# A change to a kernel

A Trainium2 kernel in Tile. Each change is traced through the code before it is run; then its result is given, and at the end why.

## The inputs

From the reference program:

~~~python
D_MODEL = 2048
BATCH = 1
SEQ = 1024
DEPTH = 1
DEC_BATCH = 1
DEC_SEQ = 64
PAST_LEN = 256
CHUNK = 64
N_META = 16
D_CONV_BR = 1024
CONV_A_W = 3
N_HEADS = 8
HEAD_DIM = 128
D_DELTA = N_HEADS * HEAD_DIM
D_QKV = 3 * D_DELTA
CONV_QKV_W = 4
D_MIX = D_CONV_BR + D_DELTA
PROJ_SIZES = (D_CONV_BR, D_CONV_BR, D_CONV_BR, D_CONV_BR, D_QKV, D_DELTA, N_HEADS, N_HEADS)
D_PROJ = sum(PROJ_SIZES)
PROJ_CUTS = [int(c) for c in np.cumsum(PROJ_SIZES)[:-1]]
EPS = 1e-6
kernel_name = "hymba_conv_gdn_stream_step"
_drawn_inputs = setup_inputs
def setup_inputs(seed: int = 0) -> dict:
    key = jax.random.key(seed)
    ks = jax.random.split(key, 16)
    f32 = jnp.float32
    nrm = jax.random.normal
    x_prompt = nrm(ks[0], (BATCH, SEQ, D_MODEL), f32)
    x_sample = nrm(ks[1], (DEC_BATCH, DEC_SEQ, D_MODEL), f32)
    state_conv_a = nrm(ks[2], (DEPTH, DEC_BATCH, CONV_A_W - 1, D_CONV_BR), f32)
    state_conv_qkv = nrm(ks[3], (DEPTH, DEC_BATCH, CONV_QKV_W - 1, D_QKV), f32)
    state_delta = 0.1 * nrm(ks[4], (DEPTH, DEC_BATCH, N_HEADS, HEAD_DIM, HEAD_DIM), f32)
    meta_tokens = nrm(ks[5], (N_META, D_MODEL), f32)
    norm_w = 1.0 + 0.02 * nrm(ks[6], (DEPTH, D_MODEL), f32)
    w_in = nrm(ks[7], (DEPTH, D_MODEL, D_PROJ), f32) * (D_MODEL ** -0.5)
    conv_a_w = nrm(ks[8], (DEPTH, CONV_A_W, D_CONV_BR), f32) * (CONV_A_W ** -0.5)
    conv_qkv_w = nrm(ks[9], (DEPTH, CONV_QKV_W, D_QKV), f32) * (CONV_QKV_W ** -0.5)
    a_log = jnp.log(jax.random.uniform(ks[10], (DEPTH, N_HEADS), f32, 1.0, 16.0))
    dt0 = jnp.exp(jax.random.uniform(ks[11], (DEPTH, N_HEADS), f32, math.log(1e-3), math.log(1e-1)))
    dt_bias = dt0 + jnp.log(-jnp.expm1(-dt0))
    o_norm_w = 1.0 + 0.02 * nrm(ks[12], (DEPTH, HEAD_DIM), f32)
    w_out = nrm(ks[13], (DEPTH, D_MIX, D_MODEL), f32) * (D_MIX ** -0.5)
    final_norm_w = 1.0 + 0.02 * nrm(ks[14], (D_MODEL,), f32)
    return {"x_prompt": x_prompt, "x_sample": x_sample,
            "state_conv_a": state_conv_a, "state_conv_qkv": state_conv_qkv, "state_delta": state_delta,
            "meta_tokens": meta_tokens, "norm_w": norm_w, "w_in": w_in, "conv_a_w": conv_a_w,
            "conv_qkv_w": conv_qkv_w, "a_log": a_log, "dt_bias": dt_bias, "o_norm_w": o_norm_w,
            "w_out": w_out, "final_norm_w": final_norm_w}
def setup_inputs(seed=0):
    import zlib
    import numpy as np
    out = dict(_drawn_inputs(seed))
    spreads = {}
    factors = {}
    for name, (base, spread) in spreads.items():
        noise = np.random.default_rng([zlib.crc32(name.encode()), seed]).standard_normal(out[name].shape)
        drawn = base * np.exp(spread * noise) if base else spread * noise
        out[name] = __import__('jax').numpy.asarray(drawn.astype(out[name].dtype))
    for name, factor in factors.items():
        out[name] = (out[name] * factor).astype(out[name].dtype)
    return out
~~~

## The kernel

This version passes the check below. Parts that the changes do not touch are left out, as marked.

~~~python
from collections import deque
from contextlib import ExitStack
import concourse.bass as bass
import concourse.tile as tile
from concourse import mybir
from concourse._compat import with_exitstack
F32 = mybir.dt.float32
F32R = mybir.dt.float32r
BF16 = mybir.dt.bfloat16
I32 = mybir.dt.int32
AF = mybir.ActivationFunctionType
ALU = mybir.AluOpType
PSUM = bass.MemoryType.PSUM
DRAM = bass.MemoryType.DRAM
P = 128
D = 2048
NK = D // P
NM = 16
NS = 64
NP_ = 1024
NH = 8
NCH = 9
NG = 3 * NH
EPS = 1e-6
BIG = 1e4
PIECES = ((0, 336), (336, 384), (720, 384))
PW = 384
KQ, QQ, VQ, ZQ = 0, 1, 2, 3
AB, AC, AX, AZ = 0, 1, 2, 3
# ... lines 30 to 33 left out
K_CW, K_CA, K_SQ, K_SA, K_NW, K_OW, K_AL, K_DT = 0, 96, 120, 192, 208, 224, 225, 233
NKP = 241
class Timed:
    def __init__(self, eng, clk, key, fixed, per):
        self._e, self._c, self._k, self._f, self._p = eng, clk, key, fixed, per
    def __getattr__(self, name):
        fn = getattr(self._e, name)
        def call(out, *a, **k):
            n = 1
            for d in out.shape[1:]:
                n *= d
            c = self._c
            c[self._k] = max(c[self._k], c["pe"]) + self._f + n * self._p
            return fn(out, *a, **k)
        return call
@with_exitstack
def hymba_kernel(ctx: ExitStack, tc: tile.TileContext, hT, x_prompt, x_sample, w_in, w_ba, w_out, cst1, cst2, par,
# ... lines 51 to 53 left out
    V = Timed(nc.vector, clk, "dve", 0.09, 0.00104)
    S = Timed(nc.scalar, clk, "act", 0.2, 0.00083)
    G, T, Q = nc.gpsimd, nc.tensor, nc.sync
    def mm(out, lhsT, rhs, start, stop):
        n = 1
        for d in rhs.shape[1:]:
            n *= d
        if lhsT.dtype == F32R:
            clk["pe"] += max(n / 2400 + 0.003, 0.107)
        else:
            clk["pe"] += 4 * max(n, lhsT.shape[1]) / 2400
        T.matmul(out, lhsT, rhs, start=start, stop=stop)
    def tr(out, in_, idn):
        clk["pe"] += 0.105
        T.transpose(out, in_, idn)
    dram = ctx.enter_context(tc.tile_pool(name="dram", bufs=1, space=DRAM))
    scr = [[[dram.tile([P, PW], F32, tag=f"s{h}{w}{p}", name=f"scr{h}{w}{p}") for p in range(3)] for w in range(4)]
           for h in range(NH)]
    yscr = [[dram.tile([P, PW], F32, tag=f"y{t}{p}", name=f"yscr{t}{p}") for p in range(3)] for t in range(16)]
    gscr = dram.tile([NH * NCH, P], F32, tag="gscr", name="gscr")
    e_in, e_out = ([dram.tile([1, 61952], F32, tag=f"{n}{i}", name=f"{n}{i}") for i in range(6)]
                   for n in ("e_in", "e_out"))
    knd, atd, qsd = ([dram.tile([P, 3, P], F32, tag=f"{n}{i}", name=f"{n}{i}") for i in range(NG)]
                     for n in ("knd", "atd", "qsd"))
    btd = [dram.tile([64, 3, 64], F32, tag=f"btd{i}", name=f"btd{i}") for i in range(NG)]
    kmd = [dram.tile([P, P], F32, tag=f"kmd{i}", name=f"kmd{i}") for i in range(NH)]
    def strided(t, dims):
        return bass.AP(t.tensor, t.offset, dims)
    def whole(t):
        return strided(t, [[416, P], [4448, 3], [1, P]])
    def blocks(t):
        return strided(t, [[4448, 12], [416, 32], [1, 32]])
    cpool = ctx.enter_context(tc.tile_pool(name="cpool", bufs=1))
    big = ctx.enter_context(tc.tile_pool(name="big", bufs=4))
    wpool = ctx.enter_context(tc.tile_pool(name="wpool", bufs=2))
    pj = ctx.enter_context(tc.tile_pool(name="pj", bufs=4, space=PSUM))
    mix = ctx.enter_context(ExitStack())
    cv = mix.enter_context(tc.tile_pool(name="cv", bufs=2))
    def const(shape, name, dt=F32):
        return cpool.tile(shape, dt, tag=name, name=name)
# ... lines 94 to 110 left out
    def rsqrt(y, t, v):
        V.tensor_scalar(t.bitcast(I32), v.bitcast(I32), 1, None, ALU.logical_shift_right)
        V.tensor_scalar(y.bitcast(I32), t.bitcast(I32), -1, 0x5F3759DF, ALU.mult, ALU.add)
        for _ in range(3):
            V.tensor_tensor(t, y, y, ALU.mult)
            V.scalar_tensor_tensor(t, t, -0.5, v, ALU.mult, ALU.mult)
            V.scalar_tensor_tensor(y, t, 1.5, y, ALU.add, ALU.mult)
    def rsqrt_of(pool, v, n, tag):
        y = pool.tile([P, n], F32, tag=tag + "y", name=tag + "y")
        t = pool.tile([P, n], F32, tag=tag + "t", name=tag + "t")
        rsqrt(y, t, v)
        return y
    big0 = big.tile([P, NK, 672], F32R, tag="big0", name="x0", bufs=1)
    xh, xl = [big0[:, :, 0:336]], [big0[:, :, 336:672]]
    raws = [big.tile([P, NK, PW], F32, tag="big", name=f"raw{p}") for p in (0, 1)]
    def x_tiles(p):
        for o, name in ((xh, "xh"), (xl, "xl")):
            o.append(big.tile([P, NK, PW], F32R, tag="big", name=f"{name}{p}"))
    x_tiles(1)
    convs = deque()
    gens = []
    done = set()
    state, scales, inv_done, pool_free = {}, {}, {}, [0.0]
    running = {}
    def step(it):
        try:
            d = next(it[1])
        except StopIteration:
            return False
        it[0] = max(clk.values()) + (d or 0.0)
        return True
    def pump():
        moved = True
        while moved:
            moved = False
            for k in list(running):
                if running[k][0] <= clk["pe"]:
                    moved = True
                    if not step(running[k]):
                        del running[k]
        while convs and clk["dve"] - clk["pe"] < 0.7:
            if not step(convs[0]):
                convs.popleft()
    def flush_convs():
        while convs:
            if not step(convs[0]):
                convs.popleft()
    class Weights:
        def __init__(self, specs, shape, *places):
            self.specs, self.shape, self.places = specs, shape, places
            self.bufs = [sum(p[2][i] for p in places) for i in range(2)]
            self.ahead = self.bufs[1]
            self.i = self.n_load = self.n_split = 0
            self.raw, self.out = deque(), deque()
        def room(self, i, kind, dt=F32R):
            pool, tag, bufs = self.places[i % len(self.places)]
            return pool.tile(self.shape, dt, tag=tag + kind, name="w" + kind, bufs=bufs[kind != "r"])
        def load(self):
            wr = self.room(self.n_load, "r", F32)
            Q.dma_start(wr, self.specs[self.n_load])
            self.raw.append(wr)
            self.n_load += 1
        def split(self):
            while self.n_load < min(self.n_split + self.bufs[0], len(self.specs)):
                self.load()
            wr = self.raw.popleft()
            wh = self.room(self.n_split, "h")
            S.copy(wh, wr)
            wl = self.room(self.n_split, "l")
            V.tensor_tensor(wl, wr, wh.bitcast(F32), ALU.subtract)
            self.out.append((wh, wl))
            self.n_split += 1
        def get(self):
            while self.n_split < min(self.i + self.ahead, len(self.specs)):
                self.split()
            self.i += 1
            return self.out.popleft()
    halo = {}
    def keep(w, src, i=0):
        t = cv.tile([P, 3], F32, tag=f"halo{w}{i}", name="halo", bufs=1)
        halo[w, i] = t[:, :src.shape[1]]
        V.tensor_copy(halo[w, i], src)
    def cvt(name, tag="raw"):
        return cv.tile([P, 387 if tag == "raw" else PW], F32, tag=tag, name=name,
                       bufs={"raw": 3, "acc": 2, "ac": 3}[tag])
    def taps(out, raw, n, w, width):
        V.tensor_scalar(out[:, :n], raw[:, 0:n], w[:, 0:1], None, ALU.mult)
        V.scalar_tensor_tensor(out[:, :n], raw[:, 1:1 + n], w[:, 1:2], out[:, :n], ALU.mult, ALU.add)
        yield
        for j in range(2, width):
            V.scalar_tensor_tensor(out[:, :n], raw[:, j:j + n], w[:, j:j + 1], out[:, :n], ALU.mult, ALU.add)
    def z_tile(h, p, ps):
        t = cvt("th")
        if p == 0:
            zr = cvt("zr")
            V.tensor_tensor(zr[:, :320], ps[:, 16:336], rs0[:, 16:336], ALU.mult)
            S.activation(t[:, :320], zr[:, :320], AF.Tanh, scale=0.5)
            yield
            o = cvt("zo", "acc")
            V.scalar_tensor_tensor(o[:, 0:64], t[:, 0:64], 1.0, zr[:, 0:64], ALU.add, ALU.mult)
            V.scalar_tensor_tensor(o[:, P:PW], t[:, 64:320], 1.0, zr[:, 64:320], ALU.add, ALU.mult)
            V.memset(o[:, 64:P], 0.0)
        else:
            o = cvt("zo", "acc")
            S.activation(t[:, :PW], ps[:, :PW], AF.Tanh, scale=0.5)
            V.scalar_tensor_tensor(o, t[:, :PW], 1.0, ps[:, :PW], ALU.add, ALU.mult)
            yield
        Q.dma_start(scr[h][ZQ][p], o)
        done.add((ZQ, h, p))
    def b_tile(h, w, p, ps):
        t24 = {QQ: 0, KQ: 8, VQ: 16}[w] + h
        raw = cvt("raw")
        if p == 0:
            n = 339
            m0 = 12 if w == QQ else 0
            V.tensor_tensor(raw[:, 86:342], ps[:, 80:336], rs0[:, 80:336], ALU.mult)
            V.tensor_tensor(raw[:, 3:67], ps[:, 16:80], rs0[:, 16:80], ALU.mult)
            V.tensor_tensor(raw[:, 70 + m0:86], ps[:, m0:16], rs0[:, m0:16], ALU.mult)
            V.tensor_copy(raw[:, 0:3], pk[:, K_SQ + 3 * t24:K_SQ + 3 * t24 + 3])
            V.memset(raw[:, 67:70 + m0], 0.0)
            V.tensor_copy(st_q[:, t24, 0, :], raw[:, 64:67])
            keep(w, raw[:, 339:342], h % 2)
        else:
            n = PW
            S.copy(raw[:, 3:387], ps[:, :PW])
            V.tensor_copy(raw[:, 0:3], halo[w, h % 2])
            if p == 2:
                V.tensor_copy(st_q[:, t24, 1, :], raw[:, 384:387])
            else:
                keep(w, raw[:, 384:387], h % 2)
        yield
        acc = cvt("acc", "acc")
        yield from taps(acc, raw, n, pk[:, K_CW + 4 * t24:K_CW + 4 * t24 + 4], 4)
        S.activation(raw[:, :n], acc[:, :n], AF.Tanh, scale=0.5)
        yield
        if p == 0:
            o = cvt("co", "acc")
            for d, s, m in ((0, 0, 64), (64, 67, 16), (P, 83, 256)):
                V.scalar_tensor_tensor(o[:, d:d + m], raw[:, s:s + m], 1.0, acc[:, s:s + m], ALU.add, ALU.mult)
            V.memset(o[:, 80:P], 0.0)
        else:
            o = acc
            V.scalar_tensor_tensor(o, raw[:, :PW], 1.0, acc, ALU.add, ALU.mult)
        Q.dma_start(scr[h][w][p], o)
        done.add((w, h, p))
    apc = {}
    def a_tile(j, w, p, ps):
        if w == AC:
            cs = cvt("cs", "ac")
            if p == 0:
                V.tensor_tensor(cs[:, 0:322], ps[:, 14:336], rs0[:, 14:336], ALU.mult)
            else:
                S.copy(cs, ps[:, :PW])
            apc[p] = cs
        elif w == AX:
            cs = apc[p]
            u = cvt("u")
            if p == 0:
                n = 322
                t = cvt("xt", "acc")
                V.tensor_tensor(t[:, 0:322], ps[:, 14:336], rs0[:, 14:336], ALU.mult)
                V.tensor_copy(u[:, 0:2], pk[:, K_SA + 2 * j:K_SA + 2 * j + 2])
                V.tensor_tensor(u[:, 2:66], t[:, 2:66], cs[:, 2:66], ALU.mult)
                V.tensor_tensor(u[:, 66:68], t[:, 0:2], cs[:, 0:2], ALU.mult)
                V.tensor_tensor(u[:, 68:324], t[:, 66:322], cs[:, 66:322], ALU.mult)
                V.tensor_copy(st_a[:, j, 0, :], u[:, 64:66])
                keep("a", u[:, 322:324], j % 2)
            else:
                n = PW
                V.tensor_tensor(u[:, 2:386], ps[:, :PW], cs, ALU.mult)
                V.tensor_copy(u[:, 0:2], halo["a", j % 2])
                if p == 2:
                    V.tensor_copy(st_a[:, j, 1, :], u[:, 384:386])
                else:
                    keep("a", u[:, 384:386], j % 2)
            yield
            yield from taps(cs, u, n, cah[:, 3 * j:3 * j + 3], 3)
        elif w == AZ:
            acc = apc[p]
            zr = cvt("za")
            if p == 0:
                V.tensor_tensor(zr[:, 0:320], ps[:, 16:336], rs0[:, 16:336], ALU.mult)
                yield
                t = cvt("th", "acc")
                S.activation(t[:, 0:320], zr[:, 0:320], AF.Tanh, scale=0.5)
                V.scalar_tensor_tensor(zr[:, 0:320], t[:, 0:320], 1.0, zr[:, 0:320], ALU.add, ALU.mult)
                V.tensor_tensor(acc[:, 0:64], zr[:, 0:64], acc[:, 0:64], ALU.mult)
                V.tensor_tensor(acc[:, 66:322], zr[:, 64:320], acc[:, 66:322], ALU.mult)
            else:
                S.activation(zr[:, :PW], ps[:, :PW], AF.Tanh, scale=0.5)
                V.scalar_tensor_tensor(zr[:, :PW], zr[:, :PW], 1.0, ps[:, :PW], ALU.add, ALU.mult)
                yield
                V.tensor_tensor(acc, zr[:, :PW], acc, ALU.mult)
        else:
            acc = apc.pop(p)
            y = cvt("ya", "raw")
            m = 320 if p == 0 else PW
            if p == 0:
                V.tensor_tensor(y[:, :m], ps[:, 16:336], rs0[:, 16:336], ALU.mult)
                yield
                V.tensor_tensor(y[:, :64], y[:, :64], acc[:, :64], ALU.mult)
                V.tensor_tensor(y[:, 64:m], y[:, 64:m], acc[:, 66:322], ALU.mult)
            else:
                V.tensor_tensor(y[:, :m], ps[:, :PW], acc, ALU.mult)
                yield
            Q.dma_start(yscr[j][p][:, :m], y[:, :m])
            done.add(("y", j, p))
        yield
    def post(kind, i, w, p, ps):
        if kind == "a":
            g = a_tile(i, w, p, ps)
        elif w == ZQ:
            g = z_tile(i, p, ps)
        else:
            g = b_tile(i, w, p, ps)
        it = [0.0, g]
        if step(it):
            convs.append(it)
    TILE0 = {("a", AB): 0, ("a", AC): 8, ("a", AX): 16, ("a", AZ): 24,
             ("b", QQ): 32, ("b", KQ): 40, ("b", VQ): 48, ("b", ZQ): 56}
    SKIP = {("a", AB): 16, ("a", AC): 14, ("a", AX): 14, ("a", AZ): 16,
            ("b", QQ): 12, ("b", KQ): 0, ("b", VQ): 0, ("b", ZQ): 16}
    ALLP = (0, 1, 2)
    AORD = (AC, AX, AZ, AB)
    jobs = [("a", j, w, (p,)) for p in ALLP for j in (0, 1) for w in AORD]
    NFIRST = len(jobs) // 3
# ... lines 337 to 341 left out
    YORD = [k for k in range(NK) if k not in (7, 15)] + [15, 7]
    stream = [None]
    def project(js, first=lambda k: None):
        ps = {}
        for j in js:
            for p in j[3]:
                ps[j[:3] + (p,)] = pj.tile([P, 512], F32, tag="pj", name=f"pj{p}")
# ... lines 349 to 362 left out
    def project_all(n):
        for _ in range(n):
            for key, ps in project([jobs.pop(0)]).items():
                post(*key, ps)
    with ExitStack() as pro:
        xs = pro.enter_context(tc.tile_pool(name="xs", bufs=1))
        pp = pro.enter_context(tc.tile_pool(name="pp", bufs=1, space=PSUM))
        one = xs.tile([P, P], F32, tag="one", name="one")
        V.memset(one, 1.0)
        W = stream[0] = Weights(chunks[:12 * NFIRST], [P, 4, P], (wpool, "w", (2, 2)), (xs, "p", (2, 2)))
        def x_load(o, p, k, n):
            a, m = PIECES[p]
            Q.dma_start(o[:, :, :m], hT[:, k:k + n, a:a + m])
        def x_pair(p, i):
            n = PIECES[p][1]
            if p < 2:
                return raws[p][:, 2 * i:2 * i + 2, :n]
            t = xs.tile([P, 2, PW], F32, tag="xr", name="xr", bufs=3)
            x_load(t, p, 2 * i, 2)
            return t
        def x_square(t, acc, i, eng):
            n = t.shape[2]
            d = acc if i == 0 else xs.tile([P, 2, PW], F32, tag="sq", name="sq", bufs=2)
            if eng is S:
                S.activation(d[:, :, :n], t, AF.Square)
            else:
                eng.tensor_tensor(d[:, :, :n], t, t, ALU.mult)
            if i:
                G.tensor_tensor(acc[:, :, :n], acc[:, :, :n], d[:, :, :n], ALU.add)
        def x_rstd(p, acc, out):
            n = PIECES[p][1]
            ps = pp.tile([P, 512], F32, tag="pp", name="ssx")
# ... lines 395 to 399 left out
            v = xs.tile([P, 3], F32, tag="v", name="v")
# ... lines 401 to 405 left out
            dg = xs.tile([P, 3, P], F32, tag="dg", name="dg")
# ... lines 407 to 409 left out
            ps = pp.tile([P, 512], F32, tag="pp", name="rsx")
# ... lines 411 to 414 left out
        def x_split(p, i, t):
            for j in range(2):
                k, n = 2 * i + j, t.shape[2]
                w = pk[:, K_NW + k:K_NW + k + 1]
                S.activation(xh[p][:, k, :n], t[:, j], AF.Copy, scale=w)
                V.scalar_tensor_tensor(xl[p][:, k, :n], t[:, j], w, xh[p][:, k, :n].bitcast(F32), ALU.mult,
                                       ALU.subtract)
        def x_later(p):
            acc = xs.tile([P, 2, PW], F32, tag="acc", name="sqa")
            ahead = deque()
            for i in range(NK):
# ... lines 426 to 432 left out
                if i == 8:
                    yield X_LAG[1]
                    rsb = xs.tile([P, PW], F32, tag="rsb", name="rsb")
# ... lines 436 to 442 left out
        X_LAG = (0.1, 2.6, 0.0, 3.4, 0.0, 1.8)
# ... lines 444 to 450 left out
        acc = xs.tile([P, 2, PW], F32, tag="acc", name="sqa")
        split = set()
        def first(kc):
            if kc in split:
                return
            split.add(kc)
            for i in (kc // 2, kc // 2 + 1):
                if i < 3:
                    x_square(x_pair(0, i), acc, i, G)
                x_split(0, i, x_pair(0, i))
        W.ahead = 1
        held = project([jobs.pop(0), jobs.pop(0)], first)
# ... lines 463 to 471 left out
        def posts(kc):
            if kc == 4:
                for key, ps in held.items():
                    post(*key, ps)
# ... lines 476 to 486 left out
    with ExitStack() as pro:
        xs = pro.enter_context(tc.tile_pool(name="gate", bufs=1))
        pp = pro.enter_context(tc.tile_pool(name="pg", bufs=2, space=PSUM))
        wb = xs.tile([P, NK, 16], F32, tag="wb", name="wb")
        Q.dma_start(wb, w_ba)
        project_all(1)
        wbs = xs.tile([P, NK, 32], F32R, tag="wbs", name="wbs")
        S.copy(wbs[:, :, 0:16], wb)
        V.tensor_tensor(wbs[:, :, 16:32], wb, wbs[:, :, 0:16].bitcast(F32), ALU.subtract)
        lg = xs.tile([32, NCH * P], F32, tag="lg", name="lg")
        V.memset(lg[:, 80:P], 0.0)
        for p in range(3):
            a, n = PIECES[p]
            ps = pj.tile([P, 512], F32, tag="pj", name="pjb")
            for k in range(NK):
                mm(ps[:32, :n], wbs[:, k, :], xh[p][:, k, :n], k == 0, False)
                mm(ps[:32, :n], wbs[:, k, :], xl[p][:, k, :n], False, k == NK - 1)
                pump()
            if p == 0:
                for d, s, m in ((0, 16, 64), (64, 0, 16), (P, 80, 256)):
                    V.tensor_tensor(lg[:, d:d + m], ps[:32, s:s + m], rs0[:32, s:s + m], ALU.mult)
            else:
                V.tensor_copy(lg[:, p * PW:(p + 1) * PW], ps[:32, :n])
        def gate():
            tl = xs.tile([P, NCH, 32], F32, tag="tl", name="tl")
            for c in range(NCH):
                tp = pp.tile([P, P], F32, tag="pp", name="tp")
                tr(tp[:, :32], lg[:, c * P:(c + 1) * P], ident[:32, :32])
                V.tensor_copy(tl[:, c, :], tp[:, :32])
                yield 0.0
            def t72(name):
                return xs.tile([P, NH, NCH], F32, tag=name, name=name)
            lb, la = t72("lb"), t72("la")
            for o, c0 in ((lb, 0), (la, 8)):
                V.tensor_tensor(o, tl[:, :, c0:c0 + 8].rearrange("p c h -> p h c"),
                                tl[:, :, 16 + c0:24 + c0].rearrange("p c h -> p h c"), ALU.add)
            th = t72("th")
            S.activation(th, lb, AF.Tanh, scale=0.5)
            V.tensor_scalar(hb, th, 0.25, 0.25, ALU.mult, ALU.add)
            V.tensor_scalar(nb, th, -0.5, -0.5, ALU.mult, ALU.add)
            V.tensor_tensor(la, la, pk[:, K_DT:K_DT + 8, None].to_broadcast([P, NH, NCH]), ALU.add)
            ab = t72("ab")
            S.activation(ab, la, AF.Abs)
            S.activation(ab, ab, AF.Exp, scale=-1.0)
            yield 0.3
            den, s1, s2, po = t72("den"), t72("s1"), t72("s2"), t72("po")
            V.tensor_scalar(den, ab, 2.0, None, ALU.add)
            V.reciprocal(den, den)
            V.tensor_tensor(s1, ab, den, ALU.mult)
            V.tensor_tensor(s2, s1, s1, ALU.mult)
            V.tensor_scalar(po, s2, 2.0 / 19, None, ALU.mult)
            yield 0.3
            for m in range(17, 1, -2):
                V.scalar_tensor_tensor(po, po, 2.0 / m, s2, ALU.add, ALU.mult)
            yield 0.5
            V.scalar_tensor_tensor(po, po, 2.0, s1, ALU.add, ALU.mult)
            V.scalar_tensor_tensor(po, la, 0.0, po, ALU.max, ALU.add)
            ea = xs.tile([P, 8], F32, tag="ea", name="ea")
            S.activation(ea, pk[:, K_AL:K_AL + 8], AF.Exp)
            V.tensor_scalar(ea, ea, -1.0, None, ALU.mult)
            g = t72("g")
            V.tensor_tensor(g, po, ea[:, :, None].to_broadcast([P, NH, NCH]), ALU.mult)
            c2 = xs.tile([P, NC2], F32, tag="c2", name="c2")
            Q.dma_start(c2, cst2)
            yield 2.8
            def summed(col, c0, c1):
                o = pp.tile([P, NH, NCH], F32, tag="pp", name="sm")
                mm(o[:, :, c0:c1], c2[:, col:col + P], g[:, :, c0:c1], True, True)
                return o[:, :, c0:c1]
            V.tensor_copy(gc[:, :, 0:1], summed(C_TRI0, 0, 1))
            V.tensor_copy(gc[:, :, 1:], summed(C_TRI, 1, NCH))
            gl, glm = t72("gl"), xs.tile([P, NH, 1], F32, tag="glm", name="glm")
            V.tensor_copy(gl[:, :, 0:1], summed(C_ONES, 0, 1))
            V.tensor_copy(glm, summed(C_ONEM, 0, 1))
            V.tensor_copy(gl[:, :, 1:], summed(C_ONE, 1, NCH))
            yield 0.3
            tp = pp.tile([P, P], F32, tag="pp", name="tp")
            tr(tp[:72, :], gc.rearrange("p h c -> p (h c)"), ident)
            gr = xs.tile([72, P], F32, tag="gr", name="gr")
            V.tensor_copy(gr, tp[:72, :])
            Q.dma_start(gscr, gr)
            yield 0.3
            S.activation(egl, gl, AF.Exp)
            V.tensor_copy(egs, egl[:, :, 0])
            eg = t72("eg")
            S.activation(eg, gc, AF.Exp)
            V.tensor_tensor(nbeg, eg, nb, ALU.mult)
            V.tensor_tensor(gl, gl, gc, ALU.subtract)
            V.tensor_scalar(gl, gl, 0.0, None, ALU.min)
            S.activation(kds, gl, AF.Exp)
            yield 0.3
            V.tensor_scalar(kds[:, :, 0], kds[:, :, 0], cst[:, C_RS:C_RS + 1], None, ALU.mult)
            V.tensor_tensor(glm, glm, gc[:, :, 0:1], ALU.subtract)
            V.tensor_scalar(glm, glm, 0.0, None, ALU.min)
            S.activation(kdm, glm[:, :, 0], AF.Exp)
            V.tensor_scalar(kdm, kdm, cst[:, C_RM:C_RM + 1], None, ALU.mult)
        running["gate"] = [0.0, gate()]
        project_all(1)
        while running:
            clk["pe"] += 0.5
            pump()
    done.add("gate")
    net = ExitStack()
    dn = net.enter_context(tc.tile_pool(name="dn", bufs=1))
    pd = net.enter_context(tc.tile_pool(name="pd", bufs=3, space=PSUM))
    po_ = net.enter_context(tc.tile_pool(name="po", bufs=1, space=PSUM))
    def tmp(name, tag, bufs, shape=(P, 3, P)):
        return dn.tile(list(shape), F32, tag=tag, name=name, bufs=bufs)
    def psd(name):
        return pd.tile([P, 4, P], F32, tag="pd", name=name)
    b32 = dn.tile([P, 3, P], F32, tag="b32", name="b32")
    b64 = dn.tile([P, 3, P], F32, tag="b64", name="b64")
    V.memset(b32, 0.0)
    V.memset(b64, 0.0)
    for e in e_out:
        Q.dma_start(whole(e), b32)
    def part(t, r, c, n):
        return bass.AP(t.tensor, t.offset + 416 * r + c, [[416, n], [4448, 3], [1, n]])
    def dn_front(h, p):
        f = 3 * h + p
        kq = tmp("kq", "kq", 1, (P, 3, 2, P))
        for i, w in ((0, KQ), (1, QQ)):
            Q.dma_start(kq[:, :, i, :], scr[h][w][p].rearrange("p (c t) -> p c t", t=P))
        gr = tmp("gr", "gr", 1)
        r0 = h * NCH + 3 * p
        Q.dma_start(gr, gscr[None, r0:r0 + 3, :].to_broadcast([P, 3, P]))
        yield 2.1
        c3 = slice(3 * p, 3 * p + 3)
        ss = dn.tile([P, 6], F32, tag="ss", name="ss", bufs=2)
        jk = dn.tile([P, P], BF16, tag="jk", name="jk")
        pq_ = psd("psq")
        for c in range(3):
            tr(pq_[:, c, :], kq[:, c, 1, :], ident)
        for c in range(3):
            S.activation(jk, pq_[:, c, :], AF.Square, accum_out=ss[:, 3 + c:4 + c])
        yield 0.0
        pk_ = psd("psk")
        for c in range(3):
            tr(pk_[:, c, :], kq[:, c, 0, :], ident)
        for c in range(3):
            S.activation(jk, pk_[:, c, :], AF.Square, accum_out=ss[:, c:c + 1])
        V.tensor_scalar(ss, ss, 4 * EPS, None, ALU.add)
        rq = rsqrt_of(dn, ss, 6, "rq")
        cq = scales[f] = dn.tile([P, 12], F32, tag="cq", name="cq", bufs=6)
        V.tensor_scalar(cq[:, 0:3], rq[:, 3:6], float(P) ** -0.5, None, ALU.mult)
        V.tensor_tensor(cq[:, 3:6], hb[:, h, c3], rq[:, 0:3], ALU.mult)
        V.tensor_tensor(rq[:, 3:6], rq[:, 0:3], rq[:, 0:3], ALU.mult)
        V.tensor_tensor(cq[:, 6:9], nbeg[:, h, c3], rq[:, 3:6], ALU.mult)
        V.tensor_tensor(cq[:, 9:12], nb[:, h, c3], rq[:, 3:6], ALU.mult)
        kn = tmp("kn", "kn", 1)
        V.tensor_tensor(kn, pk_[:, 0:3, :], kds[:, h, c3, None].to_broadcast([P, 3, P]), ALU.mult)
        Q.dma_start(knd[f], kn)
        if p == 0:
            km = dn.tile([P, P], F32, tag="km", name="km")
            V.tensor_scalar(km, pk_[:, 0, :], kdm[:, h:h + 1], None, ALU.mult)
            Q.dma_start(kmd[h], km)
        yield 0.0
        bm = tmp("bm", "bm", 1)
        for c in range(3):
            cc = 3 * p + c
            V.scalar_tensor_tensor(bm[:, c, :], gr[:, c, :], gc[:, h, cc:cc + 1], cst[:, C_MS:C_MS + P], ALU.subtract,
                                   ALU.max)
        S.activation(bm, bm, AF.Exp, scale=-1.0)
        at = tmp("at", "at", 1)
        for c in range(3):
            cc = 3 * p + c
            V.scalar_tensor_tensor(at[:, c, :], gr[:, c, :], gc[:, h, cc:cc + 1], cst[:, C_MT:C_MT + P], ALU.subtract,
                                   ALU.min)
        S.activation(at, at, AF.Exp)
        S.activation(gr, gr, AF.Exp)
        if p == 0:
            V.memset(bm[64:P, 0, 0:64], 0.0)
            V.memset(at[0:64, 0, 64:P], 0.0)
        yield 0.0
        bt = tmp("bt", "bt", 1, (64, 3, 64))
        for c in range(3):
            pm = psd("psm")
            mm(pm[:, 0:2, :], kq[:, c, 0, :], kq[:, c, :, :], True, True)
            V.scalar_tensor_tensor(bm[:, c, :], pm[:, 0, :], cq[:, 9 + c:10 + c], bm[:, c, :], ALU.mult, ALU.mult)
            V.tensor_tensor(bt[:, c, :], pm[0:64, 0, 64:P], at[0:64, c, 64:P], ALU.mult)
            V.tensor_tensor(at[:, c, :], pm[:, 1, :], at[:, c, :], ALU.mult)
            yield 0.0
        V.tensor_tensor(kq[:, :, 1, :], kq[:, :, 1, :], gr, ALU.mult)
        yield 0.2
        Q.dma_start(whole(e_in[f % 6]), bm)
        Q.dma_start(btd[f], bt)
        Q.dma_start(atd[f], at)
        Q.dma_start(qsd[f], kq[:, :, 1, :])
    def inverse(g):
        eT = dn.tile([24, 32, 32], F32, tag="eT", name="eT")
        sl = [(2 * g + i) % 6 for i in range(2)]
        for i, e in enumerate(sl):
            G.dma_start(eT[12 * i:12 * i + 12], blocks(e_in[e]))
        G.memset(eT.rearrange("m a b -> m (a b)")[:, 0:1024:33], 1.0)
        tm = dn.tile([24, 240], F32, tag="tm", name="tm")
        for j in range(1, 31):
            n = 31 - j
            t = tm[:, 0:n * j].rearrange("m (i r) -> m i r", r=j)
            G.tensor_tensor(t, eT[:, j + 1:32, j:j + 1].to_broadcast([24, n, j]),
                            eT[:, j:j + 1, 0:j].to_broadcast([24, n, j]), ALU.mult)
            G.tensor_tensor(eT[:, j + 1:32, 0:j], eT[:, j + 1:32, 0:j], t, ALU.add)
        for i, e in enumerate(sl):
            G.dma_start(blocks(e_out[e]), eT[12 * i:12 * i + 12])
        pool_free[0] = inv_done[g] = max(clk["pe"] + EL[0], pool_free[0]) + EL[1]
    EL = (5.0, 40.0)
    def dn_fronts():
        for f in range(NG):
            h, p = divmod(f, 3)
            while f % 2 == 0 and f - backs[0] > 4:
                yield 1.0
            while not {(KQ, h, p), (QQ, h, p)} <= done:
                yield 1.0
            yield from dn_front(h, p)
            if f % 2:
                inverse(f // 2)
    def dn_backs():
        for f in range(NG):
            h, p = divmod(f, 3)
            while f // 2 not in inv_done or not {(VQ, h, p), (ZQ, h, p)} <= done:
                yield 1.0
            if inv_done[f // 2] > clk["pe"]:
                yield inv_done[f // 2] - max(clk.values())
            yield from dn_back(h, p)
            backs[0] += 1
    def dn_back(h, p):
# ... lines 712 to 724 left out
        if p == 0:
            km = dn.tile([P, P], F32, tag="kmb", name="km")
            Q.dma_start(km, kmd[h])
            s = dn.tile([P, P], F32, tag="s", name="s0", bufs=2)
            Q.dma_start(s, s_delta[h])
            state[h] = s
        at = tmp("at", "atb", 1)
        Q.dma_start(at, atd[f])
        Q.dma_start(kq[:, :, 1, :], qsd[f])
        yield 2.5
        ti = tmp("ti", "ti", 1)
        V.transpose(ti.rearrange("p c t -> p (c t)"), tn.rearrange("p c t -> p (c t)"))
        yield 0.3
        px = psd("psx")
        for c in range(3):
            mm(px[:, c, :], b32[:, c, :], ti[:, c, :], True, True)
        x = tmp("x", "tb", 2)
        S.copy(x, px[:, 0:3, :])
        yield 0.3
        py = psd("psy")
        for c in range(3):
            mm(py[:, c, :], tn[:, c, :], x[:, c, :], True, True)
        V.tensor_tensor(ti, ti, py[:, 0:3, :], ALU.add)
        pv = psd("psv")
        for c in range(3):
            tr(pv[:, c, :], vT[:, c, :], ident)
        vb = tmp("vb", "vb", 1)
        V.tensor_tensor(vb, pv[:, 0:3, :], cq[:, 3:6, None].to_broadcast([P, 3, P]), ALU.mult)
        zg = tmp("zg", "tb", 2)
        Q.dma_start(zg.rearrange("p c t -> p (c t)"), scr[h][ZQ][p])
        yield 0.3
        po = po_.tile([P, 4, P], F32, tag="po", name="po")
        for c in range(3):
            cc = 3 * p + c
            s = state[h]
            pr = psd("psr")
            r = dn.tile([P, P], F32, tag="u", name="r", bufs=2)
            if cc == 0:
                mm(pr[0:64, 0, :], kq[:, c, 0, 0:64], s, True, True)
                V.tensor_copy(r[64:128], vb[64:128, 0, :])
                V.scalar_tensor_tensor(r[0:64], pr[0:64, 0, :], cq[0:64, 6:7], vb[0:64, 0, :], ALU.mult, ALU.add)
            else:
                mm(pr[:, 0, :], kq[:, c, 0, :], s, True, True)
                V.scalar_tensor_tensor(r, pr[:, 0, :], cq[:, 6 + c:7 + c], vb[:, c, :], ALU.mult, ALU.add)
            yield 0.25
            pu = psd("psu")
            mm(pu[:, 0, :], ti[:, c, :], r, True, True)
            u = dn.tile([P, P], F32, tag="u1", name="u1", bufs=1)
            S.copy(u, pu[:, 0, :])
            yield 1.05
            pu = psd("psu")
            mm(pu[:, 0, :], b64[:, c, :], u, True, True)
            V.scalar_tensor_tensor(r[64:128], pu[64:128, 0, :], cq[64:128, 9 + c:10 + c], r[64:128], ALU.mult,
                                   ALU.add)
            yield 0.25
            pu = psd("psu")
            mm(pu[:, 0, :], ti[:, c, :], r, True, True)
            u = dn.tile([P, P], F32, tag="u", name="u", bufs=2)
            S.copy(u, pu[:, 0, :])
            yield 1.05
            pn = psd("psn")
            mm(pn[:, 0, :], kn[:, c, :], u, True, True)
            if cc == 0:
                mm(pn[:, 1, :], km, u, True, True)
            sn = dn.tile([P, P], F32, tag="s", name="sn", bufs=2)
            if cc == 0:
                so = dn.tile([P, P], F32, tag="u", name="so", bufs=2)
                V.scalar_tensor_tensor(so, s, egs[:, h:h + 1], pn[:, 0, :], ALU.mult, ALU.add)
                Q.dma_start(o_ds[h], so)
                S.copy(sn, pn[:, 1, :])
            else:
                V.scalar_tensor_tensor(sn, s, egl[:, h, cc:cc + 1], pn[:, 0, :], ALU.mult, ALU.add)
            mm(po[:, c, :], at[:, c, :], u, True, False)
            mm(po[:, c, :], kq[:, c, 1, :], s, False, True)
            state[h] = sn
            yield 0.2
        if p == 2:
            Q.dma_start(o_dp[h], state[h])
        ss = dn.tile([P, 3], F32, tag="so2", name="so2", bufs=2)
        jk = dn.tile([P, P], BF16, tag="jk", name="jk")
        for c in range(3):
            S.activation(jk, po[:, c, :], AF.Square, accum_out=ss[:, c:c + 1])
        V.tensor_tensor(ss, ss, cq[:, 0:3], ALU.mult)
        V.scalar_tensor_tensor(ss, ss, 1.0 / P, cq[:, 0:3], ALU.mult, ALU.mult)
        V.tensor_scalar(ss, ss, EPS, None, ALU.add)
        ro = rsqrt_of(dn, ss, 3, "ro")
        V.tensor_tensor(ro, ro, cq[:, 0:3], ALU.mult)
        on = tmp("on", "tb", 2)
        V.tensor_tensor(on, po[:, 0:3, :], ro[:, :, None].to_broadcast([P, 3, P]), ALU.mult)
        yield 3.2
        pot = psd("pot")
        for c in range(3):
            tr(pot[:, c, :], on[:, c, :], ident)
        V.scalar_tensor_tensor(zg, pot[:, 0:3, :], owh, zg, ALU.mult, ALU.mult)
        if p == 0:
            Q.dma_start(yscr[8 + h][0][:, 0:64], zg[:, 0, 0:64])
            Q.dma_start(yscr[8 + h][0][:, 64:320], zg[:, 1:3, :].rearrange("p c t -> p (c t)"))
        else:
            Q.dma_start(yscr[8 + h][p], zg.rearrange("p c t -> p (c t)"))
        done.add(("y", 8 + h, p))
    backs = [0]
    running["front"] = [0.0, dn_fronts()]
    running["back"] = [0.0, dn_backs()]
    project_all(len(jobs) - 12)
    ys, hres = {}, {}
    rows = [[(NS, x_sample, y_s) if 3 * p + t == 0 else
             (P, x_prompt[(3 * p + t - 1) * P:(3 * p + t) * P, :], y_p[(3 * p + t - 1) * P:(3 * p + t) * P, :])
             for t in range(3)] for p in range(3)]
    def y_tiles(p):
        if p == 1:
            y0, yh = None, big.tile([P, NK, PW], F32R, tag="big", name="yh1")
        else:
            y0 = big.tile([P, NK, 672], F32R, tag="big0", name=f"yh{p}", bufs=1)
            yh, yl = y0[:, :, 0:PW], y0[:, :, 256:640]
        if p:
            yl = big.tile([P, NK, PW], F32R, tag="big", name=f"yl{p}")
        ys[p] = (yh, yl, y0)
    def y_loads(p, order, room, depth):
        m = 320 if p == 0 else PW
        ahead = deque()
        for i, k in enumerate(order):
            while len(ahead) < depth and i + len(ahead) < NK:
                j = order[i + len(ahead)]
                while ("y", j, p) not in done:
                    yield 1.0
                yr = room()
                Q.dma_start(yr[:, :m], yscr[j][p][:, :m])
                ahead.append(yr)
            if i == 0:
                yield 2.5
            yr = ahead.popleft()
            yh, yl, _ = ys[p]
            if p == 0:
                S.copy(yh[:, k, 0:64], yr[:, 0:64])
                S.copy(yh[:, k, P:PW], yr[:, 64:320])
                V.tensor_tensor(yh[:, k, 64:P], yr[:, 0:64], yh[:, k, 0:64].bitcast(F32), ALU.subtract)
                V.tensor_tensor(yl[:, k, P:PW], yr[:, 64:320], yh[:, k, P:PW].bitcast(F32), ALU.subtract)
            else:
                S.copy(yh[:, k, :], yr)
                V.tensor_tensor(yl[:, k, :], yr, yh[:, k, :].bitcast(F32), ALU.subtract)
            ready[p] += 1
            yield 0.1
    ready = [0, 0, 0]
    def h_tile(p):
        hres[p] = big.tile([P, 3, D], F32, tag="big", name=f"hres{p}")
    def h_load(p, t, n):
        ns = slice(n * 512, (n + 1) * 512)
        r, src, _ = rows[p][t]
        Q.dma_start(hres[p][:r, t, ns], src[:, ns])
    def products(o, p, t, k, wh, wl, first, last):
        yh, yl = ys[p][:2]
        ts = slice(t * P, (t + 1) * P)
        mm(o, yh[:, k, ts], wh, first, False)
        if p or t:
            mm(o, yl[:, k, ts], wh, False, False)
        mm(o, yh[:, k, ts], wl, False, last)
    def block(p, n, weights, order):
        pool = pj if n % 2 else pj2
        ps = [pool.tile([P, 512], F32, tag="pj", name=f"po{t}") for t in range(3)]
        for i, k in enumerate(order):
            wh, wl = weights(i)
            for t in range(3):
                products(ps[t], p, t, k, wh, wl, i == 0, i == NK - 1)
            if i in (4, 7, 10):
                h_load(p, i // 3 - 1, n)
            pump()
        return ps
    project_all(len(jobs) - 1)
    while running:
        clk["pe"] += 0.5
        pump()
    net.close()
    ob = ctx.enter_context(tc.tile_pool(name="ob", bufs=1, side="right"))
    pj2 = ctx.enter_context(tc.tile_pool(name="pj2", bufs=4, space=PSUM))
    W = Weights([w_out[n, k] for p in range(3) for n in range(4) for k in (range(NK) if p or n else YORD)
                 if p < 2 or n < 3], [P, 512], (ob, "wo", (5, 4)))
    yroom = lambda: ob.tile([P, PW], F32, tag="yr", name="yr", bufs=3)
    y0 = [0.0, y_loads(0, YORD, yroom, 3)]
    step(y0)
    for _ in range(5):
        W.load()
    project_all(1)
    y_tiles(0)
    h_tile(0)
    def late(i):
        return W.get()
    def first_weights(i):
        while ready[0] < min(i + 2, NK):
            step(y0)
        return W.get()
    ps0 = block(0, 0, first_weights, YORD)
    flush_convs()
    Q.dma_start(o_cq, st_q)
    Q.dma_start(o_ca, st_a)
    mix.close()
    of = ctx.enter_context(tc.tile_pool(name="of", bufs=1))
    fw = of.tile([P, D], F32, tag="fw", name="fw")
    def evac(p, t, n, ps, ssq):
        ns = slice(n * 512, (n + 1) * 512)
        r, hr = rows[p][t][0], hres[p]
        if r == NS:
            sl = of.tile([NS, 512], F32, tag="sl", name="sl")
            S.copy(sl, ps[NS:P, :])
            V.tensor_tensor(hr[:NS, t, ns], ps[:NS, :], hr[:NS, t, ns], ALU.add)
            V.tensor_tensor(hr[:NS, t, ns], hr[:NS, t, ns], sl, ALU.add)
        else:
            V.tensor_tensor(hr[:, t, ns], ps, hr[:, t, ns], ALU.add)
        jk = of.tile([P, 512], BF16, tag="jk", name="jk")
        S.activation(jk[:r], hr[:r, t, ns], AF.Square, accum_out=ssq[:r, t, n:n + 1])
    def finish(p, t, ssq, spread=0):
        r, _, dst = rows[p][t]
        hr = hres[p]
        sv = of.tile([P, 1], F32, tag="sv", name="sv", bufs=2)
        if r < P:
            V.memset(sv, 1.0)
        V.tensor_reduce(sv[:r], ssq[:r, t, :], mybir.AxisListType.X, ALU.add)
        V.tensor_scalar(sv, sv, 1.0 / D, EPS, ALU.mult, ALU.add)
        ri = rsqrt_of(of, sv, 1, "rf")
        yield FIN
        for n in range(4):
            ns = slice(n * 512, (n + 1) * 512)
            o = hr[:r, t, ns]
            if n < spread:
                S.activation(o, o, AF.Copy, scale=ri[:r])
                G.tensor_tensor(o, o, fw[:r, ns], ALU.mult)
            else:
                V.scalar_tensor_tensor(o, o, ri[:r], fw[:r, ns], ALU.mult, ALU.mult)
            (nc.scalar if n % 2 else Q).dma_start(dst[:, ns], o)
            yield FIN
    FIN = 0.6
    last = []
    def after(p, ssq):
        for t in range(3):
            yield from finish(p, t, ssq)
        if p == 0:
            y_tiles(2)
            yield from y_loads(2, range(NK), yroom, 3)
        else:
            y0 = ys[2][2]
            wa = big.tile([P, 12, 512], F32R, tag="big", name="wa")
            wb = big.tile([P, 12, 512], F32R, tag="big", name="wb")
            for k in range(NK):
                wr = ob.tile([P, 512], F32, tag="wq", name="wq", bufs=2)
                Q.dma_start(wr, w_out[3, k])
                if k < 12:
                    wh, wl, v = wa[:, k, :], wb[:, k, :], wr
                else:
                    wh, wl = [y0[:, j:j + 2, 384:640] for j in (2 * (k - 12), 2 * (k - 12) + 8)]
                    v = wr.rearrange("p (a b) -> p a b", a=2)
                yield 2.5
                S.copy(wh, v)
                V.tensor_tensor(wl, v, wh.bitcast(F32), ALU.subtract)
                last.append((wh, wl))
                yield 1.0
    for p in range(3):
        ssq = of.tile([P, 3, 4], F32, tag="ssq", name="ssq", bufs=2)
        if p == 0:
            y_tiles(1)
            h_tile(1)
            running["y1"] = [0.0, y_loads(1, range(NK), yroom, 3)]
            Q.dma_start(fw, fnw[None, :].to_broadcast([P, D]))
        elif p == 2:
            h_tile(2)
        for n in range(4):
            if p == 2 and n == 3:
                while running:
                    clk["pe"] += 0.5
                    pump()
                for t in range(3):
                    h_load(p, t, n)
                for t in range(3):
                    ps = pj.tile([P, 512], F32, tag="pj", name=f"po{t}")
# ... lines 997 to 1019 left out
    same = (seg[:, None] == seg[None, :]) & (seg[:, None] < 2)
# ... lines 1021 to 1034 left out
def kernel(**inputs):
# ... lines 1036 to 1039 left out
    def cols(v, n):
        v = v.reshape(-1, n, P)
        return np.ascontiguousarray(v.transpose(2, 1, 0)).reshape(P, -1)
# ... lines 1043 to 1059 left out
    for name, v in ins.items():
        v = np.ascontiguousarray(v)
        arrays[f"in_{name}"] = v
        args.append(nc.dram_tensor(f"in_{name}", v.shape, mybir.dt.from_np(v.dtype), kind="ExternalInput").ap())
    for name, shape in outs:
        args.append(nc.dram_tensor(f"out_{name}", shape, F32, kind="ExternalOutput").ap())
    with tile.TileContext(nc) as tc:
        with tc.manual_schedule(engines={mybir.EngineType.DVE}):
            hymba_kernel(tc, *args)
    r = run_bass_kernel_spmd(nc, [arrays], core_ids=[0]).results[0]
# ... lines 1070 to 1076 left out
~~~

## The check

Each version is built for the chip and then run in the instruction-level simulator with its race detector on. The run must end, and the outputs must be finite and agree with the reference within bounds. A version can fail by a data race, a semaphore race, a deadlock, NaN or inf, wrong values, a read of memory that it has not written, or a refusal by the build. The simulator fills memory that was never written with NaN and refuses most reads of bytes that still belong to an earlier tile. Tile gives a tile its slot at its first write; tiles of one tag take their slots in the order in which the code first writes them, while other ready work may be reordered; a deadlock over slots is found when the kernel is built. The race detector takes semaphore waits and drains, with what follows from them, as order. Queue order serves between TensorE's matmuls and transposes, except in the row-tile case below; on another engine it does not order a compute instruction's write after an earlier compute instruction's read, whatever the distance. It also counts as data races, when nothing orders them, two engines on one PSUM bank and 32-partition quadrant, reads included; two matmuls from different row tiles of one tiling mode into one bank and quadrant; and two Pool instructions in which different Q7 cores both read or both write the same 16 partitions, the cores being counted from each operand's start partition. A wait on an engine's compute instruction covers its earlier compute instructions. Most reads of SBUF or PSUM bytes last written under another tensor's name are refused, padding included.

## Change 1, to the kernel above

~~~diff
--- before.py
+++ after.py
@@ -825,6 +825,8 @@
     backs = [0]
     running["front"] = [0.0, dn_fronts()]
     running["back"] = [0.0, dn_backs()]
+    spo = ExitStack()
+    spo.enter_context(tc.manual_schedule(engines={mybir.EngineType.SP}))
     project_all(len(jobs) - 12)
     ys, hres = {}, {}
     rows = [[(NS, x_sample, y_s) if 3 * p + t == 0 else
@@ -893,6 +895,7 @@
     while running:
         clk["pe"] += 0.5
         pump()
+    spo.close()
     net.close()
     ob = ctx.enter_context(tc.tile_pool(name="ob", bufs=1, side="right"))
     pj2 = ctx.enter_context(tc.tile_pool(name="pj2", bufs=4, space=PSUM))
~~~

### Trace

1. The hunks.
 - Hunk 1: after both generators enter `running`, a new `spo = ExitStack()` enters `tc.manual_schedule(engines={mybir.EngineType.SP})`, just before `project_all(len(jobs) - 12)`.
 - Hunk 2: `spo.close()` after the `while running` drain and before `net.close()`.
 - No tile, tag, bank, shape or index changes. In that span the DMAs of `Q = nc.sync` are issued in code order.

2. Is the nesting sound? `kernel` wraps everything in `manual_schedule(engines={mybir.EngineType.DVE})`; the new context opens inside it. `net`, `mix`, `dn`, `pd`, `po_` open before `spo`, and `spo` closes before `net`, so last-in-first-out order holds. Between the hunks no pool is opened; the rest is definitions and two `project_all` calls. Whether an inner context adds SP to DVE or replaces DVE is not printed, so step 8 weighs both.

3. What can a fixed SP order break? Data dependencies point backwards in the code. A cycle needs a slot: a tile whose last access is coded after the first write of the tile that reuses its slot. If no tag does that, the earliest unissued instruction in the code can always go. So look first at each tag that SP first writes, and each tag that an SP read releases.

4. Weight raws. `split` loads while `n_load < n_split + bufs[0]`, then pops the oldest and reads it by `S.copy(wh, wr)` and the subtract. With bufs 2: raws 0 and 1 load, raw 0 is read, `n_split` becomes 1; next raw 2 loads into raw 0's slot, after both readers in code. The middle and last trips repeat this. The constructor for the later stream is left out; the rule does not depend on its count.

5. Front tiles. `kq` and `gr`, bufs 1, are loaded at the head of `dn_front`. The previous `kq` is last read by `Q.dma_start(qsd[f], kq[:, :, 1, :])`, the last line of the previous front, and `gr` by the multiply above it. `dn_fronts` runs them one after another, so the reload is coded later.
 `bm`, `bt`, `at`, `kn` are written by DVE and released by SP stores in the same front. Can DVE wait for a store stuck behind a load? That load would need something coded even earlier; no circle.

6. Six DRAM slots. `whole(e_in[f % 6])` at f=6 must follow `inverse(0)`'s Pool read of slot 0, coded after front 1. For `e_out`, `inverse(3)` rewrites slots 0 and 1 after front 7; the gate at f=6, `f - backs[0] > 4`, demands `backs[0] >= 2`, so backs 0 and 1 are coded before. At the last pair, f=22 demands 18 backs, and slots 4 and 5 last held fronts 16 and 17. `cq`, bufs 6, fits: front 23 replaces that of f=17, already finished. A front's SP store may stall the queue behind Pool's inverse, but Pool waits only on earlier coded stores and back reads.

7. Back tiles and convs.
 - In the printed lines `tb`, bufs 2, runs x, zg, on. x is last read by the `py` matmuls, coded before `on`; zg by its `yscr` stores, coded before the next x.
 - `s0` is DMA-loaded at p=0; previous states were last read by matmuls, the update or `o_dp[h-1]`, all in the previous back.
 - `u` at cc=0 runs r, u, so; so's slot is freed by `Q.dma_start(o_ds[h], so)`, coded before the next tile of the tag.
 - `atb`, `kmb` are read within their back.
 - Conv `acc` and `raw` are first written by ACT or DVE; SP only stores them at a generator's end. A conv held over by the pump would already stall in-order DVE, since each conv continues there. The `convs` limit inside `project` is left out.
 - `pd` tiles in front and printed back are consumed before any yield, so interleaving the generators does not hold all three slots.
 The loads of `tn`, `kn`, `vT` and the back's `kq` are in left-out lines; not guessed.

8. If the inner context suspended DVE's order, DVE would be scheduled by readiness in the span. Dependencies still carry waits, and tiles of a tag are still first written in code order, so steps 4 to 7 still find no circle. Timing alone moves.

9. Could a fixed order remove a wait? The Trainium skill says DMAs on one queue are not ordered in completion and the completion semaphore is what counts. Here the tile accesses, hence the tracked dependencies, are unchanged: the `scr` store to `kq` load remains a tracked DRAM dependency, and `done` only ensures that it is coded first.

10. Weighing. No value, shape or tile access moves, so wrong values, NaN and stale reads have no source. The single real risk is a slot deadlock, most sharply the `e_in` store behind Pool's inverse; the gate `f - backs[0] > 4` and the code order close it. What remains is the unseen back loads and the nested context. The forecast is a pass.

Verdict before the run: it passes the check (chance of passing: 82 in 100).

### Result

The version deadlocked.

~~~text
DeadlockException: Deadlock detected!
Tile hres0_19868 (needed by I-19992, InstDMACopy from kernel.py::875) is waiting for a slot of tag 'big' of pool 'big' (bufs=4); all of that tag's slots are held by xh1_354, xh2_1520, xl1_355, xl2_1521.
Tile zo_3967 (needed by I-3968, InstTensorScalarPtr from kernel.py::47) is waiting for a slot of tag 'acc' of pool 'cv' (bufs=2); all of that tag's slots are held by zo_3927, zo_3931.
If the tiles on a line above must be live at the same time, raise bufs= for their tag or give some of them another tag.
  line 1069, in kernel: with tile.TileContext(nc) as tc:
~~~

## Trying a fix

The message leaves `zo_3967` waiting for an `acc` slot, both held by `zo_3927` and `zo_3931`. In `z_tile`, pieces 1 and 2 write `o` in the first step, which `post` runs at once; their stores follow the `yield`. Piece 0 writes `zo` only after its `yield`, so it comes third, at the head of `convs`. Change 1's `manual_schedule` for SP puts piece 0's store before theirs: that store needs `zo_3967`, which needs a slot that only a later SP store frees. `hres0` waits for projection inputs, a consequence. Step 7 took stores at a generator's end as harmless. A repair must code the store before the generator pauses. The `AB` branch of `a_tile` likewise stores `ya`, in tag `raw`, after its `yield`.

~~~diff
--- before.py
+++ after.py
@@ -211,10 +211,11 @@
             V.scalar_tensor_tensor(o[:, P:PW], t[:, 64:320], 1.0, zr[:, 64:320], ALU.add, ALU.mult)
             V.memset(o[:, 64:P], 0.0)
+            Q.dma_start(scr[h][ZQ][p], o)
         else:
             o = cvt("zo", "acc")
             S.activation(t[:, :PW], ps[:, :PW], AF.Tanh, scale=0.5)
             V.scalar_tensor_tensor(o, t[:, :PW], 1.0, ps[:, :PW], ALU.add, ALU.mult)
+            Q.dma_start(scr[h][ZQ][p], o)
             yield
-        Q.dma_start(scr[h][ZQ][p], o)
         done.add((ZQ, h, p))
     def b_tile(h, w, p, ps):
@@ -311,8 +312,9 @@
                 V.tensor_tensor(y[:, :64], y[:, :64], acc[:, :64], ALU.mult)
                 V.tensor_tensor(y[:, 64:m], y[:, 64:m], acc[:, 66:322], ALU.mult)
+                Q.dma_start(yscr[j][p][:, :m], y[:, :m])
             else:
                 V.tensor_tensor(y[:, :m], ps[:, :PW], acc, ALU.mult)
+                Q.dma_start(yscr[j][p][:, :m], y[:, :m])
                 yield
-            Q.dma_start(yscr[j][p][:, :m], y[:, :m])
             done.add(("y", j, p))
         yield
~~~

The stores of pieces 1 and 2 now precede piece 0's write of `zo` in code, so SP can free a slot before it reaches piece 0's store. The `ya` stores likewise precede any later reuse of `raw`. Every `yield` and `done.add` keeps its place, so the generators advance as before, and no tile or space total changes. The remaining risk is a second ordering cycle through the left-out projection or back loads. A pass is likely. Chance of passing: 85 in 100.

The patched version passed the check.

The run confirms that the patch cures the ordering fault for the check, with SP still fixed over the whole span; it was not run on a chip. It gives up no `yield`. The `ya` hunks were not tested alone, so that hazard is not proven. "The `ya` stores likewise precede any later reuse of `raw`" is too broad: for piece 0 `y` is still first written before the `yield` and stored after it, as before the patch. "A repair must code the store before the generator pauses" is too strong as well: leaving these stores out of SP's fixed order, as the kernel before change 1 did, also avoids the cycle. That pieces 0, 1 and 2 of one job meet here rests partly on the left-out job lines.

## Why change 1 failed

The deciding rule, from the code and the message: on a queue held in code order, a slot's release may not be coded behind work that itself waits for the write needing that slot. SP's order and the order of first writes within tag `acc` close this cycle; DVE's fixed order is not needed for it. Before the change only DVE was held in code order. SP was free, so a store whose data was ready could be issued ahead of SP work coded before it, and that protected these lines.

On a chip. The build stops while the instructions are being ordered, so no program exists and nothing reaches a chip.

The trace in hindsight. Step 7 went wrong: "A conv held over by the pump would already stall in-order DVE, since each conv continues there." For p > 0, `z_tile` had only the store after its `yield`; no DVE instruction remained. Step 7 also said SP stores these tiles "at a generator's end" without asking whether another `acc` tile is written before that end.

Step 3 had the right test, "a tile whose last access is coded after the first write of the tile that reuses its slot", but it was never run on three successive `zo` tiles. `post`, the single `yield` and `"acc": 2` show the inversion. Step 5's "no circle" holds for the front tiles it treats; step 8 carried step 7's error on in "steps 4 to 7 still find no circle". Step 10 therefore ranked the `e_in` store first; its gate does close, and the patched version keeps that code.

To carry over. When a change fixes the issue order of a DMA queue, check each tile that the queue releases, above all one written before a generator's `yield` and released by a DMA after it. Count how many such tiles can be held when the next tile of the tag is first written, against the tag's bufs. If they fill the bufs, see whether anything coded on the queue ahead of the releases waits for that next write; if so, the build deadlocks.
